# A change to a kernel

A Trainium2 kernel in Tile. Each change is traced through the code before it is run; then its result is given, and at the end why.

## The inputs

From the reference program:

~~~python
D_MODEL = 1024
BATCH = 1
SEQ = 1024
DEPTH = 1
DEC_BATCH = 8
DEC_SEQ = 16
PAST_LEN = 512
CHUNK = 64
BAND_CHUNKS = 8
WINDOW = BAND_CHUNKS * CHUNK
ATT_HEADS = 16
ATT_HEAD_DIM = 64
ATT_WIDTH = ATT_HEADS * ATT_HEAD_DIM
MAX_REL = 256
SSD_WIDTH = 2 * D_MODEL
SSD_HEAD_DIM = 64
SSD_HEADS = SSD_WIDTH // SSD_HEAD_DIM
SSD_GROUPS = 4
SSD_STATE = 128
CONV_WIDTH = 4
CONV_CH = SSD_WIDTH + 2 * SSD_GROUPS * SSD_STATE
N_BRANCH = 2
EPS = 1e-6
IN_SIZES = (ATT_WIDTH, ATT_WIDTH, ATT_WIDTH, ATT_WIDTH, SSD_WIDTH, CONV_CH, SSD_HEADS, N_BRANCH * D_MODEL)
IN_DIM = sum(IN_SIZES)
IN_SPLITS = tuple(int(v) for v in np.cumsum(IN_SIZES)[:-1])
kernel_name = "hybrid_chunkband_ssd_streaming_step"
_drawn_inputs = setup_inputs
def setup_inputs(seed: int = 0) -> dict:
    key = jax.random.key(seed)
    ks = jax.random.split(key, 32)
    f32 = jnp.float32
    rows = min(WINDOW, PAST_LEN)
    nrm = lambda k, shp, sc: jax.random.normal(k, shp, f32) * sc
    dt0 = jnp.exp(jax.random.uniform(ks[20], (DEPTH, SSD_HEADS), f32, np.log(1e-3), np.log(1e-1)))
    return {
        "x_prompt": nrm(ks[0], (BATCH, SEQ, D_MODEL), 1.0),
        "x_sample": nrm(ks[1], (DEC_BATCH, DEC_SEQ, D_MODEL), 1.0),
        "c_prompt": nrm(ks[2], (BATCH, D_MODEL), 1.0),
        "c_sample": nrm(ks[3], (DEC_BATCH, D_MODEL), 1.0),
        "cache_k": nrm(ks[4], (DEPTH, DEC_BATCH, rows, ATT_HEADS, ATT_HEAD_DIM), 1.0),
        "cache_v": nrm(ks[5], (DEPTH, DEC_BATCH, rows, ATT_HEADS, ATT_HEAD_DIM), 1.0),
        "state_conv": nrm(ks[6], (DEPTH, DEC_BATCH, CONV_WIDTH - 1, CONV_CH), 1.0),
        "state_ssm": nrm(ks[7], (DEPTH, DEC_BATCH, SSD_HEADS, SSD_HEAD_DIM, SSD_STATE), 0.5),
        "norm_g": 1.0 + nrm(ks[8], (DEPTH, D_MODEL), 0.02),
        "w_ada": nrm(ks[9], (DEPTH, D_MODEL, 3 * D_MODEL), 0.5 * D_MODEL ** -0.5),
        "b_ada": nrm(ks[10], (DEPTH, 3 * D_MODEL), 0.01),
        "w_in": nrm(ks[11], (DEPTH, D_MODEL, IN_DIM), D_MODEL ** -0.5),
        "q_norm_g": 1.0 + nrm(ks[12], (DEPTH, ATT_HEAD_DIM), 0.02),
        "k_norm_g": 1.0 + nrm(ks[13], (DEPTH, ATT_HEAD_DIM), 0.02),
        "rel_bias": nrm(ks[14], (DEPTH, ATT_HEADS, 2 * MAX_REL + 1), 0.1),
        "w_att_proj": nrm(ks[15], (DEPTH, ATT_WIDTH, D_MODEL), ATT_WIDTH ** -0.5),
        "conv_w": nrm(ks[16], (DEPTH, CONV_WIDTH, CONV_CH), CONV_WIDTH ** -0.5),
        "conv_b": nrm(ks[17], (DEPTH, CONV_CH), 0.01),
        "dt_bias": dt0 + jnp.log(-jnp.expm1(-dt0)),
        "a_log": jnp.log(jax.random.uniform(ks[18], (DEPTH, SSD_HEADS), f32, 1.0, 16.0)),
        "d_skip": 1.0 + nrm(ks[19], (DEPTH, SSD_HEADS), 0.1),
        "ssd_norm_g": 1.0 + nrm(ks[21], (DEPTH, SSD_WIDTH), 0.02),
        "w_ssd_proj": nrm(ks[22], (DEPTH, SSD_WIDTH, D_MODEL), SSD_WIDTH ** -0.5),
        "w_out": nrm(ks[23], (DEPTH, D_MODEL, D_MODEL), D_MODEL ** -0.5),
    }
def setup_inputs(seed=0):
    import zlib
    import numpy as np
    out = dict(_drawn_inputs(seed))
    spreads = {}
    factors = {'cache_k': 8.0,
     'cache_v': 7.56,
     'q_norm_g': 8.0,
     'k_norm_g': 2.81,
     'rel_bias': 8.0,
     'conv_b': 3.789,
     'd_skip': 4.985,
     'ssd_norm_g': 8.0}
    for name, (base, spread) in spreads.items():
        noise = np.random.default_rng([zlib.crc32(name.encode()), seed]).standard_normal(out[name].shape)
        drawn = base * np.exp(spread * noise) if base else spread * noise
        out[name] = __import__('jax').numpy.asarray(drawn.astype(out[name].dtype))
    for name, factor in factors.items():
        out[name] = (out[name] * factor).astype(out[name].dtype)
    return out
~~~

## The kernel

This version passes the check below. Parts that the changes do not touch are left out, as marked.

~~~python
from contextlib import ExitStack
import concourse.bass as bass
import concourse.tile as tile
from concourse import mybir
from concourse._compat import with_exitstack
F32 = mybir.dt.float32
F32R = mybir.dt.float32r
AF = mybir.ActivationFunctionType
ALU = mybir.AluOpType
P = 128
D = 1024
KT = D // P
NP = 1024
NB = 8
NS = 16
NT = NP + NB * NS
G3 = NT // 3
NH = 16
HD = 64
NU = NH // 2
NPAIR = 16
NG = 4
PPG = NPAIR // NG
NCV = 24
HALO = 3
RW = HALO + NP + NB * (HALO + NS)
EPS = 1e-6
AHEAD = 2
GATED = (0, 1, 2, 4, 5, 6, 8, 9, 10, 13)
BIG = -1e30
COLS = 53184
QCOLS = 1024
VCOLS = 6 * 1024
RCOLS = 16 * NT + 5 * 1024 + 32
FCOLS = COLS - RCOLS - QCOLS - VCOLS
NQ = 3 * P
NQL = NQ + 32
C_ID, C_U, C_UB, C_ONE, C_BLK, C_BM, C_SEL, C_S4, C_PAR = 0, 128, 256, 384, 512, 640, 648, 680, 712
NCONST = 714
PARAMS = [("norm_g", KT), ("b_ada", 24), ("conv_w", NCV * 4), ("conv_b", NCV), ("qk_g", 2), ("dskip", NPAIR),
          ("ssd_g", NPAIR), ("dt_bias", 32), ("a_log", 32)]
NPAR = sum(w for _, w in PARAMS)
class NoSlot(Exception):
    pass
class Arena:
    def __init__(self, base, cols):
        self.base = base
        self.cols = cols
        self.live = {}
        self.freed = []
        self.tags = {}
        self.clock = 0
        self.now = [0.0]
    def set_layout(self, start, spec):
        slots = {}
        at = start
        for tag, n, size in spec:
            slots[tag] = []
            for _ in range(n):
                slots[tag].append((at, size))
                at += size
        assert at <= self.cols, at
        return slots
    def alloc(self, slots, tag, cols, cold=None):
        best = None
        for at, size in slots[tag]:
            assert cols <= size, (tag, cols, size)
            if any(a < at + size and at < a + s for a, s in self.live.items()):
                continue
# ... lines 70 to 81 left out
        _, at, size = best
        self.live[at] = size
        self.tags[at] = tag
        return at
    def release(self, at):
        size = self.live.pop(at)
        self.clock += 1
        self.freed = [x for x in self.freed if not (at <= x[0] and x[0] + x[1] <= at + size)]
        self.freed.append((at, size, self.clock, self.tags[at], self.now[0]))
class Buf:
    def __init__(self, arena, at, cols):
        self.arena, self.at, self.cols = arena, at, cols
        v = arena.base[:, at:at + cols]
        if v.dtype == F32R:
            self.r, self.ap = v, v.bitcast(F32)
        else:
            self.ap = v
    def free(self):
        self.arena.release(self.at)
@with_exitstack
def trunk_kernel(ctx: ExitStack, tc: tile.TileContext, h):
    nc = tc.nc
    sb = ctx.enter_context(tc.tile_pool(name="sb", bufs=1))
    psd = ctx.enter_context(tc.tile_pool(name="psd", bufs=2, space=bass.MemoryType.PSUM))
    psg = ctx.enter_context(tc.tile_pool(name="psg", bufs=4, space=bass.MemoryType.PSUM))
    pss = ctx.enter_context(tc.tile_pool(name="pss", bufs=1, space=bass.MemoryType.PSUM))
    drp = ctx.enter_context(tc.tile_pool(name="drp", bufs=1, space=bass.MemoryType.DRAM))
    base = sb.tile([P, FCOLS], F32, name="arena")
    arena = Arena(base, FCOLS)
    rbase = sb.tile([P, RCOLS], F32R, name="rarena")
    rarena = Arena(rbase, RCOLS)
    class Part:
        def __init__(self, name, cols, side):
            self.name, self.cols, self.side = name, cols, side
            self.arena, self.pool = Arena(None, cols), None
        def phase(self, name, dtype):
            assert not self.arena.live
            self.close()
            with tc.using_default_side(self.side):
                self.pool = tc.tile_pool(name=f"{self.name}_{name}", bufs=1)
                self.arena.base = self.pool.__enter__().tile([P, self.cols], dtype, name=f"{self.name}a_{name}")
        def close(self):
            if self.pool is not None:
                self.pool.__exit__(None, None, None)
    qpart, vpart = Part("q", QCOLS, "left"), Part("v", VCOLS, "right")
# ... lines 127 to 130 left out
    uid = [0]
    def nm(s):
        uid[0] += 1
        return f"{s}{uid[0]}"
    def pg(cols=512):
        return psg.tile([P, 512], F32, tag="g", name=nm("g"))[:, :cols]
    fixed = [0]
    def fix(cols):
        a = fixed[0]
        fixed[0] += cols
        return base[:, a:a + cols]
    cst = fix(NCONST)
    cpar = fix(NPAR)
    par, at = {}, 0
# ... lines 145 to 168 left out
    XW = 3 * 288 + 2 * 256
    L_RAW = arena.set_layout(fixed[0], [("raw", 2, 1024)])
    L_ATT = arena.set_layout(Z0, [("Q", 1, 16 * P), ("T", 5, NT), ("S", 10, 640), ("U", 2, 640), ("K", 4, 512), ("q", 1, 256), ("d", 1, 256),
                                  ("k", 1, 128), ("p", 1, 128), ("n", 2, 36 + 3 * 16), ("t", 6, 14)])
    L_ATT["Z"] = L_ATT["T"][2:]
    L_SSD = arena.set_layout(Z0, [("X", 1, XW), ("R", 2, 1184), ("t", 8, 36), ("x2", 1, 256), ("pad", 1, 320), ("T", 9, NT), ("Y", 1, 1184), ("H", 1, 1024),
                                  ("g", 3, G3), ("x", 1, 256)])
    L_SSD["x"] += L_SSD.pop("x2")
    L_HEAD = dict(L_SSD, T=[x for x in L_SSD["T"] if x[0] + x[1] <= Z0 + 7 * NT])
    L_START = arena.set_layout(Z0, [("T", 11, NT), ("ada", 5, 1024), ("e", 2, 256)])
    L_TAIL = arena.set_layout(Z0, [("T", 15, NT)])
    L_SM = arena.set_layout(Z0 + 15 * NT, [("e", 2, 384)])
    L_H = rarena.set_layout(H0, [("h", 16, NT)])
    L_W = rarena.set_layout(W0, [("w", 4, 1024)])
    L_WA = rarena.set_layout(W0, [("w", 2, 1024)])
    L_QR = rarena.set_layout(W0 + 2 * 1024, [("q", 3, 1024)])
    L_Q = qarena.set_layout(0, [("q", 1, 1024)])
    L_W3 = varena.set_layout(0, [("w", 2, 3 * 1024)])
    L_W7 = varena.set_layout(0, [("w", 2, 7 * NQL)])
    L_QS = qarena.set_layout(0, [("ada", 1, 1024)])
    L_VA = varena.set_layout(0, [("ada", 6, 1024)])
    L_VT = varena.set_layout(0, [("T", 5, 1184)])
    v_open = [False]
    def alloc(lay, tag, cols, cold=None):
        if lay is L_Q:
            try:
                return alloc(L_QR, tag, cols)
            except NoSlot:
                pass
        if lay is L_SSD and tag == "H":
            try:
                return Buf(qarena, qarena.alloc(L_QS, "ada", cols), cols)
            except NoSlot:
                pass
        if lay is L_Q or lay is L_QS:
            return Buf(qarena, qarena.alloc(lay, tag, cols), cols)
        if lay is L_W3 or lay is L_W7 or lay is L_VT or lay is L_VA:
            return Buf(varena, varena.alloc(lay, tag, cols), cols)
        if lay is L_H or lay is L_W or lay is L_WA or lay is L_QR:
            return Buf(rarena, rarena.alloc(lay, tag, cols, cold), cols)
        if (lay is L_SSD or lay is L_HEAD or lay is L_TAIL) and tag == "T" or lay is L_HEAD and tag == "Y":
            if v_open[0]:
                try:
                    return alloc(L_VT, "T", cols)
                except NoSlot:
                    pass
        return Buf(arena, arena.alloc(lay, tag, cols), cols)
    q_phase("start", F32)
    v_phase("start", F32)
    blocked = [""]
    def walloc(lay, tag, cols):
        while True:
            try:
                return alloc(lay, tag, cols)
            except NoSlot as x:
                blocked[0] = str(x)
                yield None
# ... lines 226 to 234 left out
    att_d = drp.tile([NU, P, NT], F32, name="att_d")
    y_d = drp.tile([NPAIR, P, NT], F32, name="y_d")
    acs_d = drp.tile([32, NT], F32, name="acs_d")
    eacs_d = drp.tile([32, NT], F32, name="eacs_d")
    gate_d = drp.tile([16, P, NT], F32, name="gate_d")
    def rsqrt_small(v):
        late(nc.gpsimd.memset(v[2], -0.5))
        nc.gpsimd.tensor_tensor(v[1], v[0], v[2], ALU.pow)
        for _ in range(2):
            nc.gpsimd.tensor_tensor(v[2], v[1], v[1], ALU.mult)
            nc.gpsimd.tensor_tensor(v[2], v[2], v[0], ALU.mult)
            nc.gpsimd.tensor_scalar(v[2], v[2], -0.5, 1.5, ALU.mult, ALU.add)
            nc.gpsimd.tensor_tensor(v[1], v[1], v[2], ALU.mult)
# ... lines 248 to 251 left out
    def job(*raw):
        jobs.append([len(parts) + i for i in range(len(raw))])
        parts.extend(raw)
    def w_ahead():
        while not hold[0] and loaded[0] < len(parts) and len(wraw) < 2:
            b = alloc(L_RAW, "raw", 1024)
            x = parts[loaded[0]]
            dma(b.ap[:, :x.shape[1]], x)
            wraw[loaded[0]] = b
            loaded[0] += 1
    def w_split(i, keep=lambda x: x, cold=None):
        n = len(jobs[i])
        if n == 4:
            return w_split_last(i, keep)
        if i not in wsplit:
            lay = L_W3 if n == 3 else L_WA if 0 < i < jobs_att[0] else L_W
            hi = alloc(lay, "w", n * 1024, cold)
# ... lines 269 to 275 left out
        w_ahead()
        b = wraw.pop(jobs[i][j])
        c = slice(j * 1024, (j + 1) * 1024)
        keep(nc.scalar.activation(hi.r[:, c], b.ap, AF.Copy))
# ... lines 280 to 283 left out
    def w_split_last(i, keep):
        n = NQL
        if i not in wsplit:
            hi = alloc(L_W7, "w", 7 * n)
            wsplit[i] = [hi, alloc(L_W7, "w", 7 * n), 0]
# ... lines 289 to 292 left out
        w_ahead()
        b = wraw.pop(jobs[i][j])
        pieces = [(hi.r, hi.ap, lo.r, 2 * j * n, 0, 2 * n if j < 3 else n)]
        if j == 3:
            pieces.append((row.r, row.ap, row.r[:, n:], 0, n, n))
        for h_, f_, l_, o, r, w in pieces:
            keep(nc.scalar.activation(h_[:, o:o + w], b.ap[:, r:r + w], AF.Copy))
            keep(nc.vector.tensor_tensor(l_[:, o:o + w], b.ap[:, r:r + w], f_[:, o:o + w], ALU.subtract))
        b.free()
        wsplit[i][2] = j + 1
        w_ahead()
    def w_left(i):
        return i < len(jobs) and (i not in wsplit or wsplit[i][2] < len(jobs[i]))
    def get_w(i):
        while w_left(i):
            w_split(i)
        return wsplit[i][:2]
    def w_wait(i):
        while w_left(i):
            try:
                w_split(i)
            except NoSlot as x:
                blocked[0] = str(x)
                yield None
        return wsplit[i][:2]
    def w_next(i, keep=lambda x: x):
        if w_left(i + 1):
            try:
                w_split(i + 1, keep, "q")
            except NoSlot:
                pass
    def w_done(i):
        hi, lo = wsplit.pop(i)[:2]
        if i not in handed:
            hi.free()
            lo.free()
    handed = set()
    def w_over(i, k):
        c = {3: slice(0, 512), 5: slice(512, 768), 7: slice(768, 1024)}[k]
        if k == 3:
            w_next(i)
            if i + 1 >= len(jobs) or i + 1 in wsplit or len(jobs[i]) > 1 or len(jobs[i + 1]) > 1 or jobs[i + 1][0] not in wraw:
                return
            handed.add(i)
            wsplit[i + 1] = wsplit[i][:2] + [1]
        elif i not in handed:
            return
        hi, lo, _ = wsplit[i + 1]
        b = wraw[jobs[i + 1][0]]
        nc.scalar.activation(hi.r[:, c], b.ap[:, c], AF.Copy)
        nc.vector.tensor_tensor(lo.r[:, c], b.ap[:, c], hi.ap[:, c], ALU.subtract)
        if k == 7:
            wraw.pop(jobs[i + 1][0]).free()
            w_ahead()
    widx = [0]
    att_left = [2 * NU]
    job(h["wall"][0])
    for u in range(NU - 1):
        job(*(h["wall"][1 + 4 * u + i] for i in range(3)))
        job(h["wall"][4 + 4 * u])
    job(*(h["wlast"][i] for i in range(4)))
    jobs_att = [len(jobs)]
    for x in [h["wall"][i] for i in range(29, 85)] + [h["watt"][i] for i in range(8)] + [h["wssd"][i] for i in range(16)] \
            + [h["wout"][i] for i in range(8)]:
        job(x)
    def dense(ops, evict, nk=KT, outs=1, last=False, wide=False, order=(0, 1, 2), other=False):
        i = widx[0]
        widx[0] += 1
        hi, lo = yield from w_wait(i)
        if len(jobs[min(i + 1, len(jobs) - 1)]) > 3:
            w_next(i)
        def mm(ps, o, g, k, parts=(0, 1)):
            tok = slice(g * G3, (g + 1) * G3)
            wc = slice((k * outs + o) * P, (k * outs + o + 1) * P)
            kh, kl = ops[k]
            if 0 in parts:
                nc.tensor.matmul(ps, hi.r[:, wc], kh.r[:, tok], start=k == 0, stop=False)
                nc.tensor.matmul(ps, hi.r[:, wc], kl.r[:, tok], start=False, stop=False)
            if 1 in parts:
                nc.tensor.matmul(ps, lo.r[:, wc], kh.r[:, tok], start=False, stop=k == nk - 1)
        for o in range(outs):
            if wide or (last and o == outs - 1):
                if wide or other:
                    acc = [pg(G3) for _ in range(3)]
                else:
                    sp = pss.tile([P, 2, 512], F32, tag="s", name=nm("s"))
                    acc = [psd.tile([P, G3], F32, tag="d", name=nm("d")) for _ in range(2)] + [sp[:, 0, :G3]]
                for k in range(nk):
                    while len(ops) <= k:
                        blocked[0] = "operand"
                        yield None
                    for g in range(3):
                        mm(acc[g], o, g, k)
                        if k == nk - 1:
                            yield from evict(o, g, slice(g * G3, (g + 1) * G3), acc[g]) or ()
                        yield 3 * 162.5
                    if last and o == outs - 1:
                        for x in ops[k]:
                            x.free()
                    if k == 2 and o == 0:
                        w_next(i)
                continue
            for g in order:
                if g == 2 and att_left[0] == 0:
                    ps = pg(G3)
                else:
                    ps = psd.tile([P, G3], F32, tag="d", name=nm("d"))
                for k in range(nk):
                    while len(ops) <= k:
                        blocked[0] = "operand"
                        yield None
                    mm(ps, o, g, k)
                    if nk == KT and g == order[-1] and k in (3, 5, 7):
                        w_over(i, k)
                    yield 3 * 162.5
                yield from evict(o, g, slice(g * G3, (g + 1) * G3), ps) or ()
                if o == 0 and (g == 0 or len(jobs[min(i + 1, len(jobs) - 1)]) > 1):
                    w_next(i)
        w_done(i)
    def dense_tok(evict):
        i = widx[0]
        widx[0] += 1
        hi, lo = yield from w_wait(i)
        n = NQ if len(jobs[i]) == 3 else NQL
        for t in range(9):
            ps = pg(n) if i == 1 and t == 2 else psd.tile([P, n], F32, tag="d", name=nm("d"))
            tok = slice(t * P, (t + 1) * P)
            ks = [7, 0, 1, 2, 3, 4, 5, 6] if n == NQL and t == 8 else range(KT)
            for j, k in enumerate(ks):
                if n == NQL and k == 7:
                    row = wsplit[i][3]
                    wh, wl = row.r[:, :n], row.r[:, n:2 * n]
                else:
                    wh, wl = hi.r[:, k * n:(k + 1) * n], lo.r[:, k * n:(k + 1) * n]
                kh, kl = hops[k]
                nc.tensor.matmul(ps, kh.r[:, tok], wh, start=j == 0, stop=False)
                nc.tensor.matmul(ps, kh.r[:, tok], wl, start=False, stop=False)
                nc.tensor.matmul(ps, kl.r[:, tok], wh, start=False, stop=j == KT - 1)
                yield 3 * 173.0 * n / NQ
                if n == NQL and t == 8 and k == 7:
                    row.free()
                    w_next(i, late)
            yield from evict(t, ps)
            if t in (2, 4, 6):
                w_next(i, late)
        w_done(i)
    ct_ = alloc(L_START, "e", 256)
    dma(ct_.ap, h["cT"])
    xs_in = []
    for k in range(KT):
        b = alloc(L_START, "T", NT)
        dma(b.ap, h["xT"][k])
        xs_in.append(b)
    dma(cst, h["const"])
    dma(cpar, h["par"])
    wada = []
    def ada_load(k):
        ws = [alloc(L_VA if 2 < k < 6 else L_QS if (k, i) == (2, 1) else L_START, "ada", 1024) for i in range(2)]
        for i, w in enumerate(ws):
            dma(w.ap, h["wada1"][k][:, i * 1024:(i + 1) * 1024])
        wada.append(ws)
    ada_load(0)
    w01 = [alloc(L_W, "w", 1024) for _ in range(2)]
    wsplit[0] = w01 + [1]
    hold[0] = True
    wraw[0] = alloc(L_RAW, "raw", 1024)
    dma(wraw[0].ap, parts[0])
    loaded[0] = 1
    for k in range(1, 6):
        ada_load(k)
# ... lines 463 to 473 left out
    s3 = silc.rearrange("p (j b) -> p j b", b=32)
    groups = [slice(g * G3, (g + 1) * G3) for g in range(3)]
    NO = 48
    acc = alloc(L_START, "T", NT)
    sq = [alloc(L_START, "T", NT) for _ in range(2)]
    pa = pg(9 * NO)
    pf = pg()
    late(nc.scalar.activation(acc.ap, xs_in[0].ap, AF.Square))
    for k in range(1, KT):
        s_ = sq[k % 2]
        for tok in groups if k == KT - 1 else (slice(0, NT),):
            late(nc.scalar.activation(s_.ap[:, tok], xs_in[k].ap[:, tok], AF.Square))
            late(nc.vector.tensor_tensor(acc.ap[:, tok], acc.ap[:, tok], s_.ap[:, tok], ALU.add))
        x = xs_in[k].ap
        for o in (() if k < 2 else (0, 512) if k == KT - 1 else (0,)):
            late(nc.tensor.matmul(pf, x[:, :P], x[:, o:o + 512], start=True, stop=True))
    for j in range(9):
        late(nc.tensor.matmul(pa[:, j * NO:(j + 1) * NO], acc.ap[:, j * P:(j + 1) * P], ones[:, :NO], start=True, stop=True))
    pa = pa.rearrange("p (j c) -> p j c", c=NO)[:, :, 0]
    def mod_cols(ps, w, width, late=late):
        for k in range(KT):
            j = k % 4
            c, o = divmod(k, KT // len(w))
            o *= width
            late(nc.tensor.matmul(ps[32 * j:32 * j + 32, :], s3[:, k, :], w[c].ap[:, o:o + width], start=k < 4, stop=k >= 4,
                                  tile_position=(0, 32 * j)))
    def mod_sum(p2, me, js, late=late):
        for i, j in enumerate(js):
            late(nc.tensor.matmul(p2[:, 9 * i:9 * i + 9], me[:, i * P:(i + 1) * P], sel4, start=True, stop=True))
    def mod_bias(p2, js, late=late):
        for i, j in enumerate(js):
            late(nc.vector.tensor_scalar(m3[:, j, :], p2[:, 9 * i:9 * i + 9], par["b_ada"][:, j:j + 1], None, ALU.add))
    ms, mp, p2s = {}, {}, {}
    def mod_a(k, copy=True):
        w = wada[k]
        ps = mp[k] = pg(256)
        ms[k] = alloc(L_START, "e", 256)
        mod_cols(ps, w, 256)
        for x in w:
            x.free()
        if copy:
            mod_copy(k)
    def mod_copy(k):
        late(nc.scalar.activation(ms[k].ap, mp.pop(k), AF.Copy))
    def mod_b(k):
        p2 = p2s[k] = pg(18)
        me = ms.pop(k)
        mod_sum(p2, me.ap, (k, 8 + k))
        me.free()
    def mod_c(k):
        p2 = p2s.pop(k)
        late(nc.scalar.activation(m3[:, k, :], p2[:, :9], AF.Identity, bias=par["b_ada"][:, k:k + 1]))
        late(nc.scalar.activation(a3[:, k, :], p2[:, 9:18], AF.Identity, scale=par["norm_g"][:, k:k + 1],
                                  bias=par["b_ada"][:, 8 + k:9 + k]))
    def samples(x):
        return x.ap[:, NP:].rearrange("p (b q) -> p b q", q=NS)
    def norm_x(k):
        x = xs_in[k]
        late(nc.vector.tensor_tensor(x.ap, x.ap, rbc.ap, ALU.mult))
    ht = {}
    def h_samples(k):
        x, t = xs_in[k], alloc(L_START, "T", NT)
        ht[k] = t
        ts_ = samples(t)
        late(nc.vector.tensor_tensor(ts_, samples(x), a3[:, k, 1:].unsqueeze(2).to_broadcast([P, NB, NS]), ALU.mult))
        late(nc.vector.tensor_tensor(ts_, ts_, m3[:, k, 1:].unsqueeze(2).to_broadcast([P, NB, NS]), ALU.add))
    def h_hi(k, c):
        late(nc.scalar.activation(hhi[k].r[:, c], xs_in[k].ap[:, c], AF.Identity, scale=a3[:, k, 0:1], bias=m3[:, k, 0:1]))
    def h_rest(k):
        x, t = xs_in[k], ht[k]
        late(nc.scalar.activation(t.ap[:, :NP], x.ap[:, :NP], AF.Identity, scale=a3[:, k, 0:1], bias=m3[:, k, 0:1]))
        x.free()
    def h_smp(k):
        late(nc.scalar.activation(hhi[k].r[:, NP:], ht[k].ap[:, NP:], AF.Copy))
    def h_low(k):
        late(nc.vector.tensor_tensor(hlo[k].r, ht[k].ap, hhi[k].ap, ALU.subtract))
    first = []
    def z_mm(k, wpart, hop, gs=(0, 1, 2)):
        for g in gs:
            late(nc.tensor.matmul(first[g], w01[wpart].r[:, k * P:(k + 1) * P], hop[k].r[:, groups[g]],
                                  start=k == 0 and wpart == 0 and hop is hhi, stop=k == KT - 1 and hop is hlo))
    v = [sq[1].ap[:, i * 9:(i + 1) * 9] for i in range(4)]
    def w01_high(c):
        late(nc.scalar.activation(w01[0].r[:, c], wraw[0].ap[:, c], AF.Copy))
    def w01_low(c):
        late(nc.vector.tensor_tensor(w01[1].r[:, c], wraw[0].ap[:, c], w01[0].ap[:, c], ALU.subtract))
# ... lines 560 to 570 left out
    rp = [psd.tile([P, G3], F32, tag="d", name=nm("d")) for _ in range(2)] + [pg(G3)]
    for g, tok in enumerate(groups):
# ... lines 573 to 582 left out
        if g < 2:
            w01_high(slice(256 + 384 * g, 640 + 384 * g))
    acc.free()
    sq[1].free()
    h_samples(0)
    norm_x(1)
    h_smp(0)
    sp = pss.tile([P, 2, 512], F32, tag="s", name=nm("s"))
    first.extend([sp[:, 0, :G3], sp[:, 1, :G3], pg(G3)])
    def w_high(j):
        late(nc.scalar.activation(wsplit[1][0].r[:, j * 1024:(j + 1) * 1024], wraw[1 + j].ap, AF.Copy))
    def w_low2(j):
        hi, lo, _ = wsplit[1]
        b = wraw.pop(1 + j)
        c = slice(j * 1024, (j + 1) * 1024)
        late(nc.vector.tensor_tensor(lo.r[:, c], b.ap, hi.ap[:, c], ALU.subtract))
        b.free()
    for k in range(KT):
        if k == 0:
# ... lines 602 to 616 left out
            w01_low(slice(256, 1024))
            wraw.pop(0).free()
            z_mm(0, 1, hhi)
            mod_b(2)
# ... lines 621 to 630 left out
        else:
# ... lines 632 to 652 left out
            z_mm(k, 0, hlo)
        ht.pop(k).free()
        if k == 0:
            mod_a(3, False)
# ... lines 657 to 670 left out
    def ev_z(z, keep=lambda x: x):
        def ev(o, g, tok, ps):
            keep(nc.scalar.activation(z.ap[:, tok], ps, AF.Tanh, scale=0.5))
            keep(nc.vector.scalar_tensor_tensor(z.ap[:, tok], z.ap[:, tok], 1.0, ps, ALU.add, ALU.mult))
        return ev
# ... lines 676 to 679 left out
    def ready(cond):
        while not cond():
            yield -1.0
    def until(t):
        while clock[0] < t:
            yield -1.0
    def pause(t):
        yield from until(clock[0] + t)
    def stored(*bufs):
        def wait():
            yield from pause(9000)
            for b in bufs:
                b.free()
        urgent.append(wait())
    def step(lst):
        for g in list(lst):
            try:
                c = next(g)
            except StopIteration:
                lst.remove(g)
                return True
            if c is not None and c >= 0:
                clock[0] += c
                credit[0] -= c
                return True
        return False
    def run(items):
        idle = 0
        for dgen, up, pp, ratio in items:
            urgent.extend(up)
            paced.extend(pp)
            while True:
                while step(urgent) or (credit[0] > 0 and step(paced)):
# ... lines 713 to 715 left out
                except StopIteration:
                    break
                if c is not None:
                    clock[0] += c
                    credit[0] = min(max(credit[0], -1000.0) + c * ratio, 2500.0)
# ... lines 721 to 734 left out
    def token_sums(w32, rows, s, dst):
        ps = pg(G3)
        for g in range(3):
            nc.tensor.matmul(ps[32 * g:32 * g + 32, :], w32, s.ap[:, g * G3:(g + 1) * G3], start=True, stop=True,
                             tile_position=(0, 32 * g))
        nc.scalar.activation(s.ap[:96, :G3], ps[:96, :], AF.Copy)
        yield 1280
        for g in range(3):
            dma(dst[:, g * G3:(g + 1) * G3], s.ap[32 * g:32 * g + rows, :G3])
        s.free()
    def rsqrt_dram(d0, d1, nrow, width, b):
        n = nrow * 9
        v = [b.ap[:, i * n:(i + 1) * n] for i in range(3)]
        yield from pause(2300)
        dma(v[0], d0.rearrange("a b -> (a b)").rearrange("(p j) -> p j", p=P))
        nc.gpsimd.tensor_scalar(v[0], v[0], 1.0 / width, EPS, ALU.mult, ALU.add)
        rsqrt_small(v)
        yield from pause(6500 + 220 * n)
        dma(d1.rearrange("a b -> (a b)").rearrange("(p j) -> p j", p=P), v[1])
        b.free()
        yield from pause(2300)
    sfree = [0.0]
    dts = {}
    def ev_first():
        yield from pause(9500)
        for g in (2, 0, 1):
            yield from pause(2500)
            ev_z(z_first, late)(0, g, groups[g], first[g])
    urgent.append(ev_first())
    zs = {0: z_first}
    def attention(u):
# ... lines 766 to 768 left out
        def dense_gen():
# ... lines 770 to 775 left out
            def ev(t, ps):
                while t == 8 and "turned" not in st:
                    blocked[0] = "q and k of the first tokens"
                    yield None
# ... lines 780 to 797 left out
        def prelude():
            bias = []
            for i, (t0, n) in enumerate(((0, 4), (4, 4), (8, 1))):
# ... lines 801 to 822 left out
                if i < 2:
                    tok = slice(t0 * P, (t0 + n) * P)
                    for j, (hi, lo) in enumerate(((qh, ql), (kh, kl))):
                        g = par["qk_g"][:, j:j + 1]
                        ps = pg()
                        for s in range(n):
                            o = o0 + (2 * s + j) * P
# ... lines 830 to 837 left out
                else:
# ... lines 839 to 841 left out
                    yield from pause(600)
                    ps = pg(2 * P)
                    for j in range(2):
                        nc.tensor.transpose(ps[:, j * P:(j + 1) * P], qk.ap[:, j * P:(j + 1) * P], ident)
# ... lines 846 to 863 left out
        def done():
            st["left"] -= 1
            att_left[0] -= 1
            if st["left"] == 0:
                dma(att_d[u], st["z"].ap)
                for n in ("z", "v"):
                    st[n].free()
        def exps(p, sm_, e):
            nc.scalar.activation(p, p, AF.Exp, bias=sm_[:, 4 + e:5 + e], scale=-1.0, accum_out=sm_[:, 6 + e:7 + e])
            nc.vector.reciprocal(sm_[:, 8 + e:9 + e], sm_[:, 6 + e:7 + e])
            nc.vector.tensor_scalar(p, p, sm_[:, 8 + e:9 + e], None, ALU.mult)
        def negated(p, least, ps, bap):
            late(nc.vector.tensor_tensor_reduce(p, ps, bap, -1.0, 3.0e38, ALU.add, ALU.min, least))
        def transposed(p, pt, nt):
            for j in range(0, nt, 4):
                n = min(4, nt - j)
                ps = pg()
                for s in range(n):
                    nc.tensor.transpose(ps[:, s * P:(s + 1) * P], p[:, (j + s) * P:(j + s + 1) * P], ident)
                if j == 0:
                    nc.scalar.activation(pt[:, j * P:(j + n) * P], ps[:, :n * P], AF.Copy)
                else:
                    nc.vector.tensor_copy(pt[:, j * P:(j + n) * P], ps[:, :n * P])
        def prompt():
# ... lines 888 to 892 left out
            def weigh(js, po):
# ... lines 894 to 903 left out
                for j in js:
                    for x, _ in place.pop(j):
                        if not any(x is y for q in place.values() for y, _ in q):
                            x.free()
                return cost
            ROUNDS = (
# ... lines 910 to 915 left out
            for pieces, js, ts in ROUNDS:
# ... lines 917 to 927 left out
                if js:
                    po = pg(len(js) * P)
                    cost += weigh(js, po)
                for m in sorted({x[0] for x in pieces}):
                    if m not in place:
                        at = {0: 4 * P, 2: 2 * P}.get(m, 0)
                        if m in (2, 3):
                            place[m] = [(x, at) for x, _ in place[3 - m]]
                        else:
                            place[m] = []
                            for e in range(2):
                                place[m].append(((yield from walloc(lay, "S", 640)), at))
                    if m not in mins:
                        mins[m] = yield from walloc(lay, "t", 14)
                if pieces:
                    ps = pss.tile([P, 2, 512], F32, tag="s", name=nm("s"))
                    banks = [[ps[:, e, :] for e in range(2)], [pg() for _ in range(2)]]
                for m, c, w, k, o in pieces:
                    qs = slice(m * P, m * P + P)
# ... lines 947 to 957 left out
                for m, c, w, k, o in pieces:
# ... lines 959 to 966 left out
                    if c + w == n * P:
                        if w < n * P:
                            nc.vector.tensor_tensor(sm_[:, 4:6], sm_[:, 0:2], sm_[:, 2:4], ALU.min)
                        for e in range(2):
                            x, at = place[m][e]
                            exps(x.ap[:, at:at + n * P], sm_, e)
                        mins.pop(m).free()
                        probs[m] = t
                        if m == 7:
# ... lines 976 to 979 left out
        def sample():
# ... lines 981 to 985 left out
            for bg in range(2):
# ... lines 987 to 997 left out
                ps = pss.tile([P, 2, 512], F32, tag="s", name=nm("s"))
# ... lines 999 to 1023 left out
                yield from pause(1800)
                po = pg(P)
                for j in range(5):
                    for i in range(4):
# ... lines 1028 to 1036 left out
                yield from pause(700)
                pt2 = pg(P)
                nc.tensor.transpose(pt2, os_.ap, ident)
                os_.free()
# ... lines 1041 to 1052 left out
    def conv_gen(i, lay, res):
# ... lines 1054 to 1060 left out
        def ev(o, g, tok, ps):
            if g < 2:
                nc.scalar.activation(r.ap[:, HALO + g * G3:HALO + (g + 1) * G3], ps, AF.Copy)
            else:
                n = NP - 2 * G3
                nc.scalar.activation(r.ap[:, HALO + 2 * G3:HALO + NP], ps[:, :n], AF.Copy)
                nc.scalar.activation(rs[:, :, HALO:], ps[:, n:].rearrange("p (b c) -> p b c", c=NS), AF.Copy)
        yield from dense(hops, ev)
# ... lines 1069 to 1094 left out
    def dt_gen():
# ... lines 1096 to 1101 left out
        nc.vector.tensor_tensor(c3(x), c3(dts["raw"].ap[:, :288]), b3(par["dt_bias"]), ALU.add)
        dts.pop("raw").free()
        yield 1000
        nc.scalar.activation(a, x, AF.Abs)
# ... lines 1106 to 1121 left out
        yield from pause(2500)
        pa = pg()
        nc.tensor.matmul(pa[:, :256], upper, x[:, :256], start=True, stop=True)
        nc.tensor.matmul(pa[:, 256:288], upperb, x[:, 256:], start=True, stop=True)
        nc.scalar.activation(acs, pa[:, :288], AF.Copy)
        pe = pg()
        nc.tensor.matmul(pe[:, :256], ones, x[:, :256], start=True, stop=True)
        nc.tensor.matmul(pe[:, 256:288], blk, x[:, 256:], start=True, stop=True)
# ... lines 1130 to 1138 left out
        nc.vector.tensor_tensor(dtw, dt, y, ALU.mult)
        pm = pg()
        nc.tensor.matmul(pm[:, :256], ones, a[:, :256], start=True, stop=True)
        nc.scalar.activation(decs, pm[:, :256], AF.Exp)
        yield 430
        for j in range(3):
            pt = pg()
            n = min(4, 9 - 4 * j)
            for s in range(n):
# ... lines 1148 to 1159 left out
    def gate_dense(**how):
        i = ngate[0]
        ngate[0] += 1
        def ev(o, g, tok, ps):
            t = yield from walloc(L_SSD, "g", G3)
            nc.scalar.activation(t.ap, ps, AF.Tanh, scale=0.5)
            store(gate_d[i][:, tok], t.ap)
            stored(t)
        yield from dense(hops, ev, **how)
    grp = {}
    def group_dense(g, lay):
        res = grp[g] = {"b": [], "c": [], "sq": None}
        yield from conv_gen(16 + g, lay, res["b"])
        yield from conv_gen(20 + g, lay, res["c"])
    def group_lat(g):
# ... lines 1175 to 1182 left out
        for j in range(3):
            n = min(4, 9 - 4 * j)
            c = slice(4 * j * P, (4 * j + n) * P)
            pt = pg()
            for s in range(n):
                t0 = (4 * j + s) * P
                nc.tensor.transpose(pt[:, s * P:(s + 1) * P], bt.ap[:, t0:t0 + P], ident)
            nc.scalar.activation(tok.ap[:, c], pt[:, :n * P], AF.Copy)
            yield 107 * n
            pc = pg()
            for s in range(n):
                t0 = (4 * j + s) * P
# ... lines 1195 to 1202 left out
    def ssd(p):
# ... lines 1204 to 1212 left out
        def dense_gen():
            res = st["x"] = []
            lay = L_SSD if p else L_HEAD
            while p > AHEAD and not ssd_all[p - AHEAD]:
                blocked[0] = "pairs ahead"
                yield None
# ... lines 1219 to 1222 left out
            def evz(o, g_, tok, ps):
                nc.scalar.activation(z.ap[:, tok], ps, AF.Tanh, scale=0.5)
                nc.vector.scalar_tensor_tensor(z.ap[:, tok], z.ap[:, tok], 1.0, ps, ALU.add, ALU.mult)
# ... lines 1226 to 1231 left out
        def prelude():
# ... lines 1233 to 1241 left out
            for e in range(2):
                dma(eb.ap[e * HD:(e + 1) * HD], eacs_d[hds[e]:hds[e] + 1].to_broadcast([HD, NT]))
            h0 = yield from walloc(lay, "H", NP)
            dma(h0.ap, h["h0"][p])
            yield from pause(7000)
            for e in range(2):
# ... lines 1248 to 1256 left out
                yield from pause(1000)
            st["me"] = me, eb, h0, clock[0] + 1500
        def main():
            yield from ready(lambda: ssd_all[p] and "z" in st and "cbm" in grp[g] and "t" in dts and st["x"])
# ... lines 1261 to 1270 left out
            for j in range(3):
                n = min(4, 9 - 4 * j)
                c = slice(4 * j * P, (4 * j + n) * P)
                ps = pg()
                for s in range(n):
                    t0 = (4 * j + s) * P
# ... lines 1277 to 1282 left out
            yield from ready(lambda: "me" in st)
            me, eb, h0, tm = st["me"]
            ssd_all[p + 1] = True
            xm = yield from walloc(lay, "x", 2 * P)
# ... lines 1287 to 1289 left out
            for j in range(2):
                ps = pg()
                for s in range(4):
                    c = 4 * j + s
                    nc.tensor.matmul(ps[:, s * P:(s + 1) * P], tokb.ap[:, c * P:(c + 1) * P], xw.ap[:, c * P:(c + 1) * P],
                                     start=True, stop=True)
                for s in range(4):
                    c = 4 * j + s
                    if c == 0:
                        nc.scalar.activation(hst.ap[:, 0:P], ps[:, 0:P], AF.Copy)
                        continue
                    for e in range(2):
                        o = c * P + e * HD
                        nc.vector.scalar_tensor_tensor(
                            hst.ap[:, o:o + HD], hst.ap[:, o - P:o - P + HD], e4[:, c, 2 * p + e:2 * p + e + 1],
                            ps[:, s * P + e * HD:s * P + e * HD + HD], ALU.mult, ALU.add)
                yield 4 * 213
                yield from pause(900)
            store(h["out_hp"][p], hst.ap[:, 7 * P:])
            yield from pause(1200)
            yield from until(tm)
            py = []
            for j in range(3):
                n = min(4, 9 - 4 * j)
                ps = pg()
                for s in range(n):
                    c = 4 * j + s
                    cs = slice(c * P, (c + 1) * P)
                    for e in range(2):
                        he = slice(e * HD, (e + 1) * HD)
                        nc.tensor.matmul(ps[he, s * P:(s + 1) * P], xd.ap[:, c * P + e * HD:c * P + e * HD + HD], me[e].ap[:, cs],
                                         start=True, stop=True)
                py.append(ps)
            for b in range(NB):
                for e in range(2):
                    he = slice(e * HD, (e + 1) * HD)
                    o = b * P + e * HD
                    late(nc.tensor.matmul(py[2][he, P + b * NS:P + (b + 1) * NS], h0.ap[:, o:o + HD],
                                          ct.ap[:, NP + b * NS:NP + (b + 1) * NS], start=True, stop=True))
            yield 3500
            for j in range(3):
                n = min(4, 9 - 4 * j)
                c = slice(4 * j * P, (4 * j + n) * P)
                nc.vector.scalar_tensor_tensor(x.ap[:, c], x.ap[:, c], par["dskip"][:, p:p + 1], py[j][:, :n * P], ALU.mult, ALU.add)
                s0 = 1 if j == 0 else 0
                c2 = slice((4 * j + s0) * P, (4 * j + n) * P)
                if j < 2:
                    p2 = pg()
                    for s in range(s0, n):
                        k = 4 * j + s
                        nc.tensor.matmul(p2[:, s * P:(s + 1) * P], hst.ap[:, (k - 1) * P:k * P], ct.ap[:, k * P:(k + 1) * P],
                                         start=True, stop=True)
                    v = p2[:, s0 * P:]
                else:
                    v = py[2][:, P:2 * P]
                nc.vector.tensor_tensor(eb.ap[:, c2], eb.ap[:, c2], v, ALU.mult)
                nc.vector.tensor_tensor(x.ap[:, c2], x.ap[:, c2], eb.ap[:, c2], ALU.add)
                yield 213 * n
            for t in me + [eb, xd]:
                t.free()
            stored(hst)
            h4 = h0.ap.rearrange("p (b e d) -> p b e d", e=2, d=HD)
            nc.vector.scalar_tensor_tensor(x.ap, x.ap, 0.5, z.ap, ALU.mult, ALU.mult)
            yield from pause(800)
            nc.vector.tensor_tensor(h4, h4, s4[:, :, 2 * p:2 * p + 2].unsqueeze(3).to_broadcast([P, NB, 2, HD]), ALU.mult)
            yield from pause(1800)
            store(y_d[p], x.ap)
            nc.scalar.activation(z.ap, x.ap, AF.Square)
            stored(x)
            yield from pause(2000)
            sp = pss.tile([P, 2, 512], F32, tag="s", name=nm("s"))[:, :, :2 * P]
            pq = [sp[:, 0], sp[:, 1], pg(2 * P), pg(2 * P)]
            for r in range(4):
                rw = slice(32 * r, 32 * r + 32)
                nc.tensor.matmul(pq[r], tokb.ap[rw, NP:], xm.ap[rw], start=True, stop=True)
            xm.free()
            yield 440
            hp = h0.ap[:, :4 * P].rearrange("p (j c) -> p j c", c=2 * P)
            nc.vector.tensor_tensor(hp, hp, sp, ALU.add)
            for r in (2, 3):
                c = slice(2 * r * P, 2 * (r + 1) * P)
                nc.vector.tensor_tensor(h0.ap[:, c], h0.ap[:, c], pq[r], ALU.add)
            xw.free()
            if res["sq"] is None:
                res["sq"] = z
            else:
                nc.vector.tensor_tensor(res["sq"].ap, res["sq"].ap, z.ap, ALU.add)
                z.free()
            yield from pause(1200)
            store(h["out_hs"][p], h0.ap)
            stored(h0)
            if p % PPG == PPG - 1:
                s = res["sq"]
                for t in (tokb, res["cbm"], res["ct"]):
                    t.free()
                yield from pause(4500)
                r0 = drp.tile([1, NT], F32, name=nm("ya"))
                r1 = res["r"] = drp.tile([1, NT], F32, name=nm("yb"))
                yield from token_sums(ones[:, :32], 1, s, r0)
                yield from rsqrt_dram(r0, r1, 1, 512, nb)
                if p == NPAIR - 1:
                    dts["x"].free()
        return dense_gen(), [prelude()], [main()], 0.5
    gates = []
    def gates_dense():
        n = 16 - len(GATED)
        for i in range(n):
            yield from gate_dense(last=i == n - 1)
    def split(t, ops):
        hi = yield from walloc(L_H, "h", NT)
        lo = yield from walloc(L_H, "h", NT)
        nc.scalar.activation(hi.r, t.ap, AF.Copy)
        yield from pause(900)
        nc.vector.tensor_tensor(lo.r, t.ap, hi.ap, ALU.subtract)
        t.free()
        ops.append((hi, lo))
    att_ops, out_ops = [], []
    ssd_ops = [[] for _ in range(NG)]
    def att_prep():
        yield from ready(lambda: ssd_all[NPAIR])
        for u in range(NU):
            t = yield from walloc(L_TAIL, "T", NT)
            dma(t.ap, att_d[u])
            yield from pause(3000)
            urgent.append(split(t, att_ops))
    def gate_loads():
        yield from ready(lambda: len(att_ops) >= NU - 1)
        for i in range(16):
            t = yield from walloc(L_TAIL, "T", NT)
            dma(t.ap, gate_d[i])
            gates.append(t)
            yield from pause(5000 if i < 2 else 10500)
    def ssd_prep(g):
        yield from ready(lambda: len(ssd_ops[g - 1]) == PPG if g else len(att_ops) == NU)
        rb = yield from walloc(L_TAIL, "T", NT)
        dma(rb.ap, grp[g]["r"].to_broadcast([P, NT]))
        ts = []
        for j in range(PPG + 1):
            if j < PPG:
                t = yield from walloc(L_TAIL, "T", NT)
                dma(t.ap, y_d[g * PPG + j])
                ts.append(t)
                yield from pause(4500 if g else 11000)
            if j:
                p, t = g * PPG + j - 1, ts[j - 1]
# ... lines 1435 to 1438 left out
    def att_dense():
        for c in range(8):
            def ev(o, g, tok, ps, c=c):
                while len(gates) <= c:
                    blocked[0] = "gates"
                    yield None
                x = gates[c].ap[:, tok]
                nc.vector.scalar_tensor_tensor(x, x, 1.0, ps, ALU.add, ALU.mult)
            yield from dense(att_ops, ev, last=c == 7, wide=c == 0, other=True)
    def ssd_dense(g):
        for cp in range(4):
            def ev(o, g_, tok, ps, cp=cp):
                c = 2 * cp + o
                t = alloc(L_SM, "e", G3)
                nc.vector.scalar_tensor_tensor(t.ap, gates[8 + c].ap[:, tok], 1.0, ps, ALU.add, ALU.mult)
                nc.vector.tensor_tensor(gates[c].ap[:, tok], gates[c].ap[:, tok], t.ap, ALU.add)
                t.free()
                if g == NG - 1 and g_ == 2:
                    gates[8 + c].free()
                    urgent.append(split(gates[c], out_ops))
# ... lines 1459 to 1462 left out
    def mod_gate():
        yield from ready(lambda: len(gates) >= 2)
        for i in range(2):
# ... lines 1466 to 1471 left out
            yield from pause(6000)
            ps, p2 = pg(), pg(36)
            mod_cols(ps, ws, 512)
            me = ws[0].ap[:, :512]
# ... lines 1476 to 1488 left out
    def out_dense():
        for c in range(8):
            x = yield from walloc(L_TAIL, "T", NT)
            dma(x.ap, h["xT"][c])
            def ev(o, g, tok, ps, c=c, x=x):
                n = G3 if g < 2 else NP - 2 * G3
                a = g * G3
                nc.vector.scalar_tensor_tensor(x.ap[:, a:a + n], ps[:, :n], m3[:, 16 + c, 0:1], x.ap[:, a:a + n], ALU.mult, ALU.add)
                if g == 2:
# ... lines 1498 to 1509 left out
    def head_dense():
        yield from group_dense(0, L_HEAD)
# ... lines 1512 to 1524 left out
def kernel(**inputs):
# ... lines 1526 to 1530 left out
    def lay(a):
        return np.ascontiguousarray(a)
    def kblock(w, c0, n):
        kt = w.shape[0] // P
        return w[:, c0:c0 + n].reshape(kt, P, n).transpose(1, 0, 2).reshape(P, kt * n)
    def cmaj(v):
        return v.reshape(-1, P).T
# ... lines 1538 to 1547 left out
        .reshape(KT, P, 256).transpose(1, 0, 2).reshape(P, 2048) for k in range(KT)]))
# ... lines 1549 to 1580 left out
    ar["qk_g"] = lay(np.stack([np.tile(f["q_norm_g"][0], 2), np.tile(f["k_norm_g"][0], 2)], 1))
# ... lines 1582 to 1609 left out
    ar["dt_bias"] = lay(np.tile(f["dt_bias"][0][None], (P, 1)))
    ar["a_log"] = lay(np.tile(f["a_log"][0][None], (P, 1)))
    s0 = f["state_ssm"][0].reshape(NB, NPAIR, P, P)
    ar["h0"] = lay(s0.transpose(1, 3, 0, 2).reshape(NPAIR, P, NB * P))
    const = np.zeros((P, NCONST), f32)
    i = np.arange(P)
    const[:, C_ID:C_ID + P] = np.eye(P)
    const[:, C_U:C_U + P] = i[:, None] <= i[None, :]
    same = (i[:, None] // NS) == (i[None, :] // NS)
# ... lines 1619 to 1625 left out
    ar["const"] = const
    ar["par"] = lay(np.concatenate([ar.pop(n) for n, _ in PARAMS], 1))
    nc = bacc.Bacc("TRN2", target_bir_lowering=False, num_devices=1)
    h, arrays = {}, {}
    for n, a in ar.items():
        arrays[f"in_{n}_dram"] = a
        h[n] = nc.dram_tensor(f"in_{n}_dram", a.shape, mybir.dt.from_np(a.dtype), kind="ExternalInput").ap()
    outs = {"out_y": (KT, P, NT), "out_k": (NU, P, 640), "out_v": (NU, P, 640), "out_conv": (NCV, P, 9 * HALO),
            "out_hp": (NPAIR, P, P), "out_hs": (NPAIR, P, NB * P)}
    for n, s in outs.items():
        h[n] = nc.dram_tensor(f"{n}_dram", s, F32, kind="ExternalOutput").ap()
    with tile.TileContext(nc, schedule_with_timeline_sim=True) as tc:
        trunk_kernel(tc, h)
    r = run_bass_kernel_spmd(nc, [arrays], core_ids=[0]).results[0]
# ... lines 1640 to 1649 left out
    co = r["out_conv_dram"].reshape(NCV, P, 9, HALO).transpose(2, 3, 0, 1).reshape(9, HALO, NCV * P)
    hp = r["out_hp_dram"].transpose(0, 2, 1)
    hs = r["out_hs_dram"].reshape(NPAIR, P, NB, P).transpose(2, 0, 3, 1)
    return (yp, ys, kv[0][0], kv[1][0], lay(co[:1]).reshape(1, 1, HALO, NCV * P), lay(hp).reshape(1, 1, 32, HD, P),
            kv[0][1], kv[1][1], lay(co[1:]).reshape(1, NB, HALO, NCV * P), lay(hs).reshape(1, NB, 32, HD, P))
~~~

## The check

Each version is built for the chip and then run in the instruction-level simulator with its race detector on. The run must end, and the outputs must be finite and agree with the reference within bounds. A version can fail by a data race, a semaphore race, a deadlock, NaN or inf, wrong values, a read of memory that it has not written, or a refusal by the build. The simulator fills memory that was never written with NaN and refuses most reads of bytes that still belong to an earlier tile. Tile gives a tile its slot at its first write; tiles of one tag take their slots in the order in which the code first writes them, while other ready work may be reordered; a deadlock over slots is found when the kernel is built. The race detector takes semaphore waits and drains, with what follows from them, as order. Queue order serves between TensorE's matmuls and transposes, except in the row-tile case below; on another engine it does not order a compute instruction's write after an earlier compute instruction's read, whatever the distance. It also counts as data races, when nothing orders them, two engines on one PSUM bank and 32-partition quadrant, reads included; two matmuls from different row tiles of one tiling mode into one bank and quadrant; and two Pool instructions in which different Q7 cores both read or both write the same 16 partitions, the cores being counted from each operand's start partition. A wait on an engine's compute instruction covers its earlier compute instructions. Most reads of SBUF or PSUM bytes last written under another tensor's name are refused, padding included.

## Change 1, to the kernel above

~~~diff
--- before.py
+++ after.py
@@ -355,6 +355,13 @@
     for x in [h["wall"][i] for i in range(29, 85)] + [h["watt"][i] for i in range(8)] + [h["wssd"][i] for i in range(16)] \
             + [h["wout"][i] for i in range(8)]:
         job(x)
+    pair = []
+    def half_pair(cols):
+        if not pair:
+            sp = pss.tile([P, 2, 512], F32, tag="s", name=nm("s"))
+            pair.extend(sp[:, e, :] for e in range(2))
+        pair.append(pair.pop(0))
+        return pair[-1][:, :cols]
     def dense(ops, evict, nk=KT, outs=1, last=False, wide=False, order=(0, 1, 2), other=False):
         i = widx[0]
         widx[0] += 1
@@ -394,7 +401,7 @@
                 continue
             for g in order:
                 if g == 2 and att_left[0] == 0:
-                    ps = pg(G3)
+                    ps = half_pair(G3)
                 else:
                     ps = psd.tile([P, G3], F32, tag="d", name=nm("d"))
                 for k in range(nk):
@@ -1357,16 +1364,13 @@
             nc.scalar.activation(z.ap, x.ap, AF.Square)
             stored(x)
             yield from pause(2000)
-            sp = pss.tile([P, 2, 512], F32, tag="s", name=nm("s"))[:, :, :2 * P]
-            pq = [sp[:, 0], sp[:, 1], pg(2 * P), pg(2 * P)]
+            pq = [pg(2 * P) for _ in range(3)] + [half_pair(2 * P)]
             for r in range(4):
                 rw = slice(32 * r, 32 * r + 32)
                 nc.tensor.matmul(pq[r], tokb.ap[rw, NP:], xm.ap[rw], start=True, stop=True)
             xm.free()
             yield 440
-            hp = h0.ap[:, :4 * P].rearrange("p (j c) -> p j c", c=2 * P)
-            nc.vector.tensor_tensor(hp, hp, sp, ALU.add)
-            for r in (2, 3):
+            for r in range(4):
                 c = slice(2 * r * P, 2 * (r + 1) * P)
                 nc.vector.tensor_tensor(h0.ap[:, c], h0.ap[:, c], pq[r], ALU.add)
             xw.free()
~~~

### Trace

1. The diff, hunk by hunk.
 - Hunk 1 adds `pair` and `half_pair(cols)`. One `pss` tile (tag "s", [P, 2, 512] F32, two 2 KiB banks) is created on the first call; every call rotates the list and returns a view of one of the two banks.
 - Hunk 2, in `dense`: the third token group, when `att_left[0] == 0`, takes `half_pair(G3)` (384 columns) where it took `pg(G3)`.
 - Hunk 3, in ssd `main`: `pq` becomes three `pg(2 * P)` tiles and one `half_pair(2 * P)` view. The fresh `pss` tile and the joint `hp` add are gone; four adds of 256 columns replace them.

2. PSUM space. `psd` holds 2 banks, `psg` 4, and `pss` one tile of 2 banks: 8 in all, unchanged. A view of 384 fp32 is 1536 bytes and one of 256 is 1024 bytes, each inside one 2 KiB bank. Closed.

3. The adds in `main`. For r = 0..3, `c` is 0:256, 256:512, 512:768, 768:1024, so `h0` is covered once over its 1024 columns. The old `hp` covered 0:512 from `sp[:, 0]` and `sp[:, 1]`, which were `pq[0]` and `pq[1]`. Each new add has one PSUM input and one SBUF input on VectorE, as the Trainium skill's PSUM page allows (at most one tensor input from PSUM). The values agree.

4. Row tiles. The four matmuls use `tokb.ap[rw, NP:]` with rows 32r..32r+31, so they are four different row tiles. Their outputs are three separate `psg` tiles and one half of the pair, hence four banks. No two row tiles of this loop share a bank.

5. Can the rotation hand out a bank whose accumulation is still open? `dense` takes half A and issues 8 k-steps with yields; `main` in between may take B, writing it with a single `start=True, stop=True` matmul. The next `dense` group then gets A, after its own previous evict was issued. A clash would need a second `half_pair` call from `main` within one group of 8 steps, about 8 × 487 = 3900 clock units, while a `main` spends many more than that in its pauses. On the printed lines no clash shows; Tile's tracking of the same tile orders reuse after the evict. Not a finding.

6. Lifetime of the pair's tile. `if not pair:` is true once only, so the tile is the same from first call to the last user in the kernel. Tile frees a slot only after all accessors of its tile. The question: does any other tile of tag "s" come after the pair is made and before its last use? `pss` has `bufs=1`.

7. The remaining creators of tag "s" are: `first` at the start, `prompt` and `sample` of attention, and `dense` in its `last` branch:
 `sp = pss.tile([P, 2, 512], F32, tag="s", name=nm("s"))`.
 The first is early. For attention, `done()` lowers `att_left` from 2*NU = 16; the dense use of the pair needs 0, so those tiles lie before it.

8. The `last` branch. It is taken when `last and o == outs - 1`, with `wide` and `other` false. `att_dense` passes `other=True`, so it takes `pg`. `gates_dense` calls `gate_dense(last=i == n - 1)` with n = 16 − 10 = 6, and `gate_dense` passes only `**how` to `dense(hops, ev, **how)`. At i = 5, `other` is False and outs = 1, so a new "s" tile is made, with `acc[2] = sp[:, 0, :G3]`. The lines that place `gates_dense` in the item list are left out, but it ends with `for x in ops[k]: x.free()` on `hops`, so it must be the final projection from `hops`, after every pair's conv and z projections.

9. Is the pair made before that? Pair 15's `dense_gen` waits for `ssd_all[13]`, set inside main 12. Main 0 ran long before, with its `half_pair(2 * P)`. Every `hops` projection after attention that goes through the g loop also calls `half_pair(G3)` at g = 2; gates i = 0..4 of `gates_dense` themselves do, attention being over by then. So the pair's tile is first written before the new `sp`.

10. Is the pair used after it? `att_dense` with c = 0 is wide and uses `pg`. With c = 1..6, `last` and `wide` are false, so the g loop runs, `att_left[0]` is 0, and g = 2 takes `half_pair(G3)`. Those matmuls write the old tile, after the new one in code order.

11. Could the scheduler run those later users first and so release the pair? They read `att_ops`, whose `hi` and `lo` come from `alloc(L_H, "h", NT)` in `split`. `L_H` has 16 slots, all held by `hops` (8 hi and 8 lo), and only the last gate's dense frees them. So the splits overwrite bytes that the last gate's matmuls read, and must follow those matmuls.

12. The cycle. The last gate's matmul for g = 2 writes `sp` and needs the "s" slot. The slot needs the release of the pair's tile. The release needs all its accessors, among them the g = 2 matmuls of `att_dense`. Those need `att_ops`, whose writes need the last gate's matmuls to have read `hops`, its g = 2 matmuls included. No reordering opens this. Before the change every "s" tile was short-lived, and that group used `pg`.

13. Remaining places. The new `psg` load in `main` is three tiles against four slots; each is read by an add just after the matmuls, so no other wait arises there. No new operand breaks an engine rule.

14. Weighing. The values and banks of the new code check out. The long-lived pair in a one-slot tag, with another "s" tile in the last gate's dense between its uses, forms a wait cycle on every schedule. The forecast is a deadlock over the slot, to be found when the kernel is built.

Verdict before the run: it deadlocks (chance of passing: 4 in 100).

### Result

The version deadlocked.

~~~text
DeadlockException: Deadlock detected!
Tile s913_14932 (needed by I-14942, InstMatmult from kernel.py::376) is waiting for a slot of tag 's' of pool 'pss' (bufs=1); all of that tag's slots are held by s572_7947.
If the tiles on a line above must be live at the same time, raise bufs= for their tag or give some of them another tag.
  line 1641, in kernel: with tile.TileContext(nc, schedule_with_timeline_sim=True) as tc:
~~~

## Trying a fix

Steps 8 and 12 found it: s913_14932 is the last gate's `sp`, and s572_7947, which holds the one slot of tag 's' in `pss`, is the tile in `pair`. That group needs a bank outside `pss`, and no half may rotate back to another user during its long accumulation; `pg` gives both.

~~~diff
--- before.py
+++ after.py
@@ -383,6 +383,5 @@
                     acc = [pg(G3) for _ in range(3)]
                 else:
-                    sp = pss.tile([P, 2, 512], F32, tag="s", name=nm("s"))
-                    acc = [psd.tile([P, G3], F32, tag="d", name=nm("d")) for _ in range(2)] + [sp[:, 0, :G3]]
+                    acc = [psd.tile([P, G3], F32, tag="d", name=nm("d")) for _ in range(2)] + [pg(G3)]
                 for k in range(nk):
                     while len(ops) <= k:
~~~

No printed tile of tag 's' is then created between the pair's uses, so the wait cycle is gone. PSUM stays at 8 banks. The last gate holds one of four `psg` slots over its 8 steps; `py` with `p2` in a late `main` wants four, but the gate's matmuls and eviction do not depend on them and can release the slot. A left-out user of tag 's' or an early rotation of the halves remains the risk. Chance of passing: 82 in 100.

The patched version passed the check.

The run confirms that the slot deadlock is gone and values and races are in order; the patched version was not run on a chip. The patch cures the fault and keeps the change whole: the last gate's third group, which took a fresh `pss` tile and never the pair, now takes a `psg` tile. "That group needs a bank outside `pss`" is too strong: a view from `half_pair` asks for no new slot either. The patched version still rotates the halves between `dense` and `main`, and its values show no harm from an early rotation in that schedule.

## Why change 1 failed

A slot is released only after every accessor of its tile, and tiles of one tag are first written in code order. With `bufs=1`, a tile kept by `if not pair:` therefore bars any later tile of tag "s" until its last user has run. Its users after the last gate include `att_dense` for c = 1 to 6, and these need the last gate's matmuls to have run first, so neither side can start. Before change 1 the third groups used `pg(G3)` and `main` took a fresh "s" tile each time, so no "s" tile outlived its own use.

The trace in hindsight. The forecast was right. Steps 8, 10, 11 and 12 decided it and hold, with step 10 finding late users and step 12 closing the cycle. In step 12, "that group used `pg`" is true of the third groups of `att_dense` only; the last gate's third group took a fresh `sp` before the change too. The recounts hold: 16 − 10 = 6 gates, six `att_dense` columns (c = 1 to 6) on the pair, and 8 × 487.5 = 3900 clock units. Two links rested on left-out lines: the place of `gates_dense` in the item list (step 8), and `hops` filling all 16 `L_H` slots (step 11). The result is consistent with both without printing them. Step 7 orders the attention tiles only against the use in `dense`; `main` calls `half_pair` with no test of `att_left` on its own printed lines, and neither run reports a wait there. Step 5's finding that no open half is reused was not reached by the first run; the patched version keeps `half_pair` in the group loop and in `main`, and its passing supports the finding there. The bound in step 5 is incomplete, though: it counts only the 8 k-steps, while the evict of `gate_dense` can wait in `walloc(L_SSD, "g", G3)` before it reads the half, and a second `half_pair` call from `main` in that wait would clash as well.

To carry over. When a change turns a short-lived tile into one kept for reuse in a tag with `bufs=1`, list every other creator of that tag and check that none comes between the kept tile's first and last use, unless all the kept tile's later uses can run without waiting for that creator's work.
